# A change to a kernel

A Trainium2 kernel in Tile for eight cores. Each change is traced through the code before it is run; then its result is given, and at the end why.

## The inputs

From the reference program:

~~~python
D_MODEL = 1024
BATCH = 1
SEQ = 512
DEPTH = 1
SSD_INNER = D_MODEL
SSD_HEAD_DIM = 64
SSD_HEADS = SSD_INNER // SSD_HEAD_DIM
SSD_GROUPS = 4
SSD_STATE = 128
SSD_CHUNK = 128
SSD_CONV = 4
SSD_BC = SSD_GROUPS * SSD_STATE
SSD_CONV_CH = SSD_INNER + 2 * SSD_BC
DT_MIN = 0.001
DT_MAX = 0.1
ATT_HEAD_DIM = 64
ATT_HEADS = D_MODEL // 128
ATT_INNER = ATT_HEADS * ATT_HEAD_DIM
Q_BLOCK = 128
N_GROUPS = 4
EXPERTS_PER_GROUP = 4
N_EXPERTS = N_GROUPS * EXPERTS_PER_GROUP
TOP_K = 2
EXPERT_FF = D_MODEL // 2
IN_SIZES = (SSD_INNER, SSD_CONV_CH, SSD_HEADS, ATT_INNER, ATT_INNER, ATT_INNER, ATT_HEADS, D_MODEL, D_MODEL)
N_IN = sum(IN_SIZES)
N_MOD = 6
DEEPNORM_ALPHA = (2 * DEPTH) ** 0.25
DEEPNORM_BETA = (8 * DEPTH) ** -0.25
LN_EPS = 1e-5
kernel_name = 'hybrid_ssd_fox_hmoe_deepnorm_adaln'
~~~

The reference program's inputs, by name, type and shape, before any split over the cores:

~~~text
x: bfloat16 [1, 512, 1024]
c: bfloat16 [1, 1024]
w_mod: bfloat16 [1, 1024, 6144]
b_mod: bfloat16 [1, 6144]
w_in: bfloat16 [1, 1024, 6680]
conv_w: bfloat16 [1, 4, 2048]
conv_b: bfloat16 [1, 2048]
dt_bias: bfloat16 [1, 16]
a_log: bfloat16 [1, 16]
d_skip: bfloat16 [1, 16]
ssd_norm_w: bfloat16 [1, 1024]
forget_b: bfloat16 [1, 8]
w_ssd_o: bfloat16 [1, 1024, 1024]
w_att_o: bfloat16 [1, 512, 1024]
w_o: bfloat16 [1, 1024, 1024]
ln1_g: bfloat16 [1, 1024]
ln1_b: bfloat16 [1, 1024]
w_router_group: bfloat16 [1, 1024, 4]
b_router_group: bfloat16 [1, 4]
w_router_expert: bfloat16 [1, 1024, 16]
b_router_expert: bfloat16 [1, 16]
w_gate: bfloat16 [1, 16, 1024, 512]
w_up: bfloat16 [1, 16, 1024, 512]
w_down: bfloat16 [1, 16, 512, 1024]
ln2_g: bfloat16 [1, 1024]
ln2_b: bfloat16 [1, 1024]
~~~

## The kernel

This version passes the check below. Parts that the changes do not touch are left out, as marked.

~~~python
import numpy as np
import concourse.bass as bass
from concourse import mybir
from concourse.libnrt import PhysicalAddress, get_dma_mask_from_physical, logical_to_physical_core_id
_BF = mybir.dt.bfloat16
_F32 = mybir.dt.float32
_I32 = mybir.dt.int32
_AF = mybir.ActivationFunctionType
_OP = mybir.AluOpType
_AX = mybir.AxisListType
_ALPHA = float(2.0 ** 0.25)
_EPS = 1e-5
_G = [list(range(8))]
_ALL8 = ("core_a", "core_b", "hbm")
def input_shard_spec():
    return {
        "x": (None, _ALL8, None),
        "dt_bias": (None, _ALL8),
        "a_log": (None, _ALL8),
        "d_skip": (None, _ALL8),
        "forget_b": (None, _ALL8),
    }
def _constants(nc):
    import ml_dtypes
    i = np.arange(128)
    ident = np.eye(128)
    triu = (i[:, None] <= i[None, :]).astype(np.float32)
    before = ((i[:, None] < i[None, :]) & (i[:, None] // 64 == i[None, :] // 64)).astype(np.float32)
    iota1 = np.tile(np.arange(1, 65)[None, :], (128, 1))
    neg = np.where(i[None, :] > i[:, None], -1e30, 0.0)
    return nc.inline_tensor(np.concatenate([ident, neg, before, iota1, triu], 1).astype(ml_dtypes.bfloat16), name="cb16")
def kernel(tc, ins, outs, dbg=None):
    nc = tc.nc
    pe, dve, act, pool, sp = nc.tensor, nc.vector, nc.scalar, nc.gpsimd, nc.sync
    cb_d = _constants(nc)
    with tc.sbuf_pool(name="sb", bufs=1) as sb, tc.psum_pool(name="ps", bufs=1) as ps, \
# ... lines 37 to 42 left out
        def T(shape, dt, name):
            tag = share.get(name, name)
            seen[name] = seen.get(name, -1) + 1
            return sb.tile(list(shape), dt, name=f"{name}_{seen[name]}", tag=tag)
        nps = [0]
        def P(shape, dt, tag, bufs):
            nps[0] += 1
            return ps.tile(list(shape), dt, name=f"{tag}{nps[0]}", tag=tag, bufs=bufs)
        def PM(shape, dt=_F32):
            return P(shape, dt, "m", 4)
        def PT(shape, dt=_BF):
            return P(shape, dt, "t", 2)
        def PS(shape, dt=_F32):
            return P(shape, dt, "s", 2)
        def D(name, ap):
            if dbg is not None:
                dbg(tc, name, ap)
        def after(dma, ins):
            tc.add_manual_dep(dma.ins, ins.ins.name, mybir.DependencyInfo(mybir.DependencyClass.Sync, mybir.DependencyReason.DATA),
                              reason="load pacing")
            return dma
        xs = T([64, 1024], _BF, "xs")
        sp.dma_start(out=xs[:], in_=ins["x"][0])
        cb = T([128, 960], _BF, "cb")
        act.dma_start(out=cb[:, 0:128], in_=cb_d[:, 0:128])
        c8 = T([8, 128], _BF, "c8")
        act.dma_start(out=c8[:], in_=ins["c"][0].rearrange("(k p) -> k p", p=128))
        identb, negb, beforeb = (cb[:, j * 128:j * 128 + 128] for j in range(3))
        iota1, triub, onesb, triones = cb[:, 384:448], cb[:, 448:576], cb[:, 576:704], cb[:, 448:960]
        wm1 = T([128, 8, 256], _BF, "wm1")
        wm2 = T([128, 8, 512], _BF, "wm2")
        wmd = ins["w_mod"][0].rearrange("(k p) n -> p k n", p=128)
        bm6 = T([6, 128], _BF, "bm6")
        pv = T([24, 128], _BF, "pv")
# ... lines 77 to 79 left out
        pg = pid // 2
        win = ins["w_in"][0].rearrange("(k p) n -> p k n", p=128)
        w_vfd = T([128, 8, 68], _BF, "w_vfd")
        w_xbc = T([128, 2, 8, 128], _BF, "w_xbc")
        sp.dma_start(out=wm1[:], in_=wmd[:, :, bass.ds(pid * 256, 256)])
        bmd = ins["b_mod"][0].rearrange("(k p) -> k p", p=128)
        sp.dma_start(out=bm6[0:2, :], in_=bmd[bass.ds(pid * 2, 2), :])
        sp.dma_start(out=bm6[2:6, :], in_=bmd[bass.ds(pid * 4 + 16, 4), :])
        sp.dma_start(out=w_xbc[:, 1], in_=win[:, :, bass.ds(pid % 2 * 512 + pg * 128 + 2048, 128)])
        wr = T([128, 8, 20], _BF, "wr")
        sp.dma_start(out=wr[:, :, 0:4], in_=ins["w_router_group"][0].rearrange("(k p) n -> p k n", p=128))
        sp.dma_start(out=wr[:, :, 4:20], in_=ins["w_router_expert"][0].rearrange("(k p) n -> p k n", p=128))
        rb = T([4, 20], _BF, "rb")
        dve.memset(rb[:], 0.0)
        sp.dma_start(out=rb[3:4, 0:4], in_=ins["b_router_group"][:, :])
        sp.dma_start(out=rb[3:4, 4:20], in_=ins["b_router_expert"][:, :])
        sm = T([128, 7], _BF, "sm")
        act.preload_act_table_set("natural_log_exp_and_others")
# ... lines 98 to 100 left out
        onesw = T([128, 512], _BF, "onesw")
        pool.memset(onesw[:], 1.0)
        u0 = T([128, 515], _BF, "u0")
        pool.memset(u0[:, 0:3], 0.0)
        hA = T([128, 8, 8, 64], _BF, "hA")
        mods = T([128, 8, 2], _F32, "mods")
        mods2 = T([128, 8, 4], _F32, "mods2")
        BC2 = T([128, 2, 512], _BF, "BC2")
        cc0 = tc.collective(replica_groups=_G, shared_outs=[hA[:], mods[:], mods2[:], BC2[:]], sems=5)
        cc = cc0.__enter__()
        pida = pool.partition_id()
        pga_ = pida // 2
        cv = T([10, 128], _BF, "cv")
        cwd, cbd_ = ins["conv_w"][0], ins["conv_b"]
        for j, off in enumerate((pida * 128, pida % 2 * 512 + pga_ * 128 + 1024)):
            pool.dma_start(out=cv[4 * j:4 * j + 4, :], in_=cwd[:, bass.ds(off, 128)])
            pool.dma_start(out=cv[8 + j:9 + j, :], in_=cbd_[:, bass.ds(off, 128)])
        def warm(n, tag="s"):
            w_ = P([128, 512], _F32, tag, 2)
            for _ in range(n):
                pe.matmul(w_[:], onesw[:, 0:128], onesw[:], start=True, stop=True)
# ... lines 122 to 127 left out
        act.activation(rs[:], mv[:, 1:2], _AF.Ln, bias=eps[0:64, 0:1])
        act.activation(rs[:], rs[:], _AF.Exp, scale=-0.5)
        warm(4)
        pc = PT([128, 8])
        pe.transpose(pc[:], c8[:], identb[0:8, 0:8])
        cT = T([128, 8], _F32, "cT")
        dve.tensor_copy(cT[:], pc[:])
        ca = T([128, 8], _F32, "ca")
        act.activation(ca[:], cT[:], _AF.Abs)
        act.activation(ca[:], ca[:], _AF.Exp, scale=-1.0)
        nx = T([64, 1024], _BF, "nx")
        dve.tensor_scalar(nx[:], xs[:], mv[:, 0:1], rs[:], _OP.subtract, _OP.mult)
        cn = T([128, 8], _F32, "cn")
        dve.scalar_tensor_tensor(cn[:], cT[:], 0.0, ca[:], _OP.is_ge, _OP.max)
# ... lines 142 to 145 left out
        dve.tensor_tensor(cs[:], cn[:], ca[:], _OP.mult)
        warm(4)
        pnx = PT([128, 8, 64])
        for k in range(8):
            pe.transpose(pnx[:, k, :], nx[:, k * 128:k * 128 + 128], identb[0:64, 0:64])
        nT = T([128, 8, 64], _BF, "nT")
        dve.tensor_copy(nT[:], pnx[:])
        rep_ = "R p k t -> S p R k t"
        inc0 = cc.remote_dma_broadcast_einops(hA[:, :, 0:4], nT[:, 0:4], remote_sem=cc.sems[0], repeat=rep_)
        pbm = PT([128, 8])
        pe.transpose(pbm[:, 0:6], bm6[:], identb[0:6, 0:6])
        bmT = T([128, 6], _F32, "bmT")
        dve.tensor_copy(bmT[:], pbm[:, 0:6])
        def gemv(w, n, j0):
            pm = P([128, n], _F32, "t" if j0 else "s", 2)
            for k in range(8):
                for t in range(n):
                    pe.matmul(pm[:, t:t + 1], w[:, k, t * 128:t * 128 + 128], cs[:, k:k + 1], start=k == 0 and t == 0, stop=k == 7, skip_group_check=True)
            mine = T([128, n], _F32, f"mine{j0}")
            dve.tensor_tensor(mine[:], pm[:], bmT[:, j0:j0 + n], _OP.add)
            return mine
        mine = gemv(wm1, 2, 0)
        inc1 = cc.remote_dma_broadcast_einops(mods[:], mine[:], remote_sem=cc.sems[1], repeat="R p f -> S p R f")
        inc4 = cc.remote_dma_broadcast_einops(hA[:, :, 4:8], nT[:, 4:8], remote_sem=cc.sems[4], repeat=rep_)
        tick = T([1, 2], _F32, "tick")
        sent = pool.memset(tick[:], 0.0)
        after(sp.dma_start(out=w_xbc[:, 0], in_=win[:, :, bass.ds(pid * 128 + 1024, 128)]), sent)
        pool.memset(cb[:, 576:960], 1.0)
        pool.memset(onesf, 1.0)
        pool.tensor_copy(identf, identb)
        for h in range(2):
            pool.tensor_tensor(pairf[:, h * 64:h * 64 + 64], identf[:, 0:64], identf[:, 64:128], _OP.add)
        pool.tensor_scalar(pairf, pairf, 1.0 / 1024, None, _OP.mult)
        cc.wait_inc(cc.sems[1], inc1, acquire=[mods[:]])
        cc.wait_inc(cc.sems[0], inc0, acquire=[hA[:, :, 0:4]])
        for j, nm in enumerate(("ssd_norm_w", "ln1_g", "ln1_b")):
            pool.dma_start(out=pv[8 * j:8 * j + 8, :], in_=ins[nm][0].rearrange("(k p) -> k p", p=128))
        m16, m32 = mods[:].rearrange("p r f -> p (r f)"), mods2[:].rearrange("p r f -> p (r f)")
        sh1 = m16[:, 0:8]
        pxx = PT([128, 8, 64])
        for k in range(8):
            pe.transpose(pxx[:, k, :], xs[:, k * 128:k * 128 + 128], identb[0:64, 0:64])
        axT = T([128, 8, 64], _F32, "axT")
        act.activation(axT[:], pxx[:], _AF.Copy, scale=_ALPHA)
        warm(10)
        sc1p = T([128, 8], _F32, "sc1p")
        dve.tensor_scalar(sc1p[:], m16[:, 8:16], 1.0, None, _OP.add)
        hT = T([128, 8, 512], _BF, "hT")
        for k in range(8):
            if k == 4:
                cc.wait_inc(cc.sems[4], inc4, acquire=[hA[:, :, 4:8]])
            o = hT[:, k, :].rearrange("p (r t) -> p r t", r=8)
            if k % 3 == 2:
                act.activation(o, hA[:, :, k, :], _AF.Identity, bias=sh1[:, k:k + 1], scale=sc1p[:, k:k + 1])
            else:
                dve.tensor_scalar(o, hA[:, :, k, :], sc1p[:, k:k + 1], sh1[:, k:k + 1], _OP.mult, _OP.add)
        D("hT", hT[:])
        pcv = PT([128, 16])
        pe.transpose(pcv[:, 0:10], cv[:], identb[0:10, 0:10])
        cvT = T([128, 10], _F32, "cvT")
# ... lines 206 to 210 left out
        sp.dma_start(out=w_vfd[:, :, 0:64], in_=win[:, :, bass.ds(pid * 64 + 4112, 64)])
        sp.dma_start(out=w_vfd[:, :, 64:65], in_=win[:, :, bass.ds(pid + 4624, 1)])
        sp.dma_start(out=w_vfd[:, :, 65:67], in_=win[:, :, bass.ds(pid * 2 + 3072, 2)])
        for j, nm in enumerate(("dt_bias", "a_log", "d_skip", "forget_b")):
            sp.dma_start(out=sm[:, 2 * j:min(2 * j + 2, 7)], in_=ins[nm][0].partition_broadcast(128))
        sp.dma_start(out=cb[:, 128:576], in_=cb_d[:, 128:576])
        w_qk = T([128, 8, 128], _BF, "w_qk")
        sp.dma_start(out=w_qk[:, :, 0:64], in_=win[:, :, bass.ds(pid * 64 + 3088, 64)])
        sp.dma_start(out=w_qk[:, :, 64:128], in_=win[:, :, bass.ds(pid * 64 + 3600, 64)])
        w_z = T([128, 8, 128], _BF, "w_z")
        sp.dma_start(out=w_z[:], in_=win[:, :, bass.ds(pid * 128, 128)])
        w_g = T([128, 8, 256], _BF, "w_g")
        sp.dma_start(out=w_g[:], in_=win[:, :, bass.ds(pid * 256 + 4632, 256)])
        wg, wu, wd = [], [], []
        def load_expert(e, part, gate=None):
            t, n, shp, lst = (("wg", "w_gate", [128, 8, 512], wg), ("wu", "w_up", [128, 8, 512], wu),
                              ("wd", "w_down", [128, 4, 1024], wd))[part]
            lst.append(T(shp, _BF, f"{t}{e}"))
            d = sp.dma_start(out=lst[e][:], in_=ins[n][0, bass.ds(pid * 2 + e, 1)].rearrange("o (k p) n -> p (o k) n", p=128))
            if gate is not None:
                after(d, gate)
        def proj(w, p=None, ks=range(8)):
            p = PM([128, 512]) if p is None else p
            for k in ks:
                pe.matmul(p[:], w[:, k, :], hT[:, k, :], start=k == 0, stop=k == 7, skip_group_check=True)
            return p
        pBC = proj(w_xbc[:, 1])
        bcv = T([128, 512], _F32, "bcv")
# ... lines 239 to 254 left out
        dve.tensor_scalar(dsk[:], identb, sf[:], None, _OP.mult)
        act.activation(u0[:, 3:515], px[:], _AF.Copy)
        def silu(v, j):
            th = T([128, 512], _F32, f"th{j}")
            act.activation(th[:], v[:], _AF.Tanh)
            o = T([128, 512], _BF, f"s{j}")
            dve.scalar_tensor_tensor(o[:], th[:], 1.0, v[:], _OP.add, _OP.mult)
            return o
        BC = silu(bcv, 1)
        pool.tensor_copy(triuf, triub)
        pool.tensor_tensor(strictf, onesf, triuf, _OP.subtract)
        for arm in tc.SwitchCoreId([mybir.EngineType.Pool]):
            rank = arm.logical % 8
            for r in (rank ^ 1, rank):
# ... lines 269 to 271 left out
                assert mask == 0xffff
                cc.remote_dma(BC2[:, rank % 2], BC[:], remote_sem=cc.sems[3], pid=dst.pnc, routing_id=dst.rid, dma_engine_mask=mask)
        sentb = pool.memset(tick[:], 0.0)
        after(sp.dma_start(out=wm2[:], in_=wmd[:, :, bass.ds(pid * 512 + 2048, 512)]), sentb)
        pvf = PM([128, 4, 67])
        for c in range(4):
            for k in range(8):
                pe.matmul(pvf[:, c, :], hT[:, k, c * 128:c * 128 + 128], w_vfd[:, k, 0:67], start=k == 0, stop=k == 7)
        ppv = PT([128, 24])
        pe.transpose(ppv[:], pv[:], identb[0:24, 0:24])
        pcn = PM([128, 512])
# ... lines 283 to 287 left out
        b3 = [128, 4, 3]
        dve.tensor_tensor(spx[:], pvf[:, :, 64:67], sgn[:].unsqueeze(1).to_broadcast(b3), _OP.mult)
        dve.tensor_tensor(spx[:], spx[:], sbi[:].unsqueeze(1).to_broadcast(b3), _OP.add)
        act.preload_act_table_set("natural_log_exp_and_others")
        act.activation(spa[:], spx[:], _AF.Abs)
        act.activation(spa[:], spa[:], _AF.Exp, scale=-1.0)
        act.activation(spa[:], spa[:], _AF.Ln, bias=1.0)
        act.preload_act_table_set("exp_and_others")
        vt = T([128, 4, 64], _BF, "vt")
        dve.tensor_copy(vt[:], pvf[:, :, 0:64])
        xcv = T([128, 512], _F32, "xcv")
        dve.tensor_scalar(xcv[:], pcn[:], cvT[:, 8:9], None, _OP.add)
        dve.scalar_tensor_tensor(spl[:], spx[:], 0.0, spa[:], _OP.max, _OP.add)
        ax = T([128, 4, 3], _F32, "ax")
        dve.tensor_copy(ax[:, :, 0:1], spl[:, :, 0:1])
        dve.scalar_tensor_tensor(ax[:, :, 1:3], spl[:, :, 1:3], -1.0, nA[:].unsqueeze(1).to_broadcast([128, 4, 2]), _OP.mult, _OP.mult)
        ahl = T([128, 2, 4, 3], _BF, "ahl")
        dve.tensor_copy(ahl[:, 0], ax[:])
        dve.tensor_tensor(ahl[:, 1], ax[:], ahl[:, 0], _OP.subtract)
        dt = spl[:, :, 1:3]
        a8 = ax[:].rearrange("p c h -> p (c h)")
        pvT = T([128, 3, 8], _F32, "pvT")
        dve.tensor_copy(pvT[:].rearrange("p a b -> p (a b)"), ppv[:])
        g1, b1 = pvT[:, 1, :], pvT[:, 2, :]
        xT = silu(xcv, 0)
        pqk = proj(w_qk)
        qT = T([64, 512], _BF, "qT")
        kT = T([64, 512], _BF, "kT")
        act.activation(qT[:], pqk[0:64, :], _AF.Copy, scale=0.125)
        dve.tensor_copy(kT[:], pqk[64:128, :])
        cc.wait_inc(cc.sems[3], 32, acquire=[BC2[:]])
        bT, cTt = BC2[:, 0], BC2[:, 1]
        pa = PS([128, 36])
        pe.matmul(pa[:, 0:12], strictf, a8, start=True, stop=True)
        pe.matmul(pa[:, 12:24], onesf, a8, start=True, stop=True)
        pe.matmul(pa[:, 24:36], triuf, a8, start=True, stop=True)
        pa_ = pa[:].rearrange("p (q c h) -> p q c h", q=3, c=4)
        ea = T([128, 2, 4, 2], _F32, "ea")
        act.activation(ea[:], pa_[:, 0:2, :, 1:3], _AF.Exp)
        nac = T([128, 4, 2], _F32, "nac")
        dve.tensor_scalar(nac[:], pa_[:, 2, :, 1:3], -1.0, None, _OP.mult)
        w2 = T([128, 4, 2], _F32, "w2")
        dve.tensor_tensor(w2[:], dt, ea[:, 0], _OP.mult)
        pAs, eA, dc, cw, mh = [], [], [], [], []
        for h in range(2):
            pA = PM([128, 4, 128])
            for c in range(4):
                for q in range(2):
                    pe.matmul(pA[:, c, :], ahl[:, q, c, h + 1:h + 2].to_broadcast([128, 128]), triub, start=c == 0 and q == 0, stop=False,
                              skip_group_check=True)
            pAs.append(pA)
            eA.append(T([128, 384], _BF, f"eA{h}"))
            act.activation(eA[h][:], pA[:, 1:4, :].rearrange("p c l -> p (c l)"), _AF.Exp)
            cw.append(T([128, 384], _BF, f"cw{h}"))
            pool.tensor_tensor(cw[h][:], eA[h][:], cTt[:, 128:512], _OP.mult)
        def diagonals(t, r, ks):
            for k in ks:
                pool.tensor_scalar(t[:, k, :], identb, r(k), None, _OP.mult)
        dg1 = T([128, 8, 128], _BF, "dg1")
        diagonals(dg1, lambda k: g1[:, k:k + 1], range(8))
        pbt = PT([128, 4, 128])
        for c in range(3):
            pe.transpose(pbt[:, c, :], bT[:, c * 128:c * 128 + 128], identb)
        pxt = PT([128, 4, 128])
        for c in range(4):
            pe.transpose(pxt[:, c, :], xT[:, c * 128:c * 128 + 128], identb)
        pcb = PS([128, 4, 128])
        for c in range(4):
            pe.matmul(pcb[:, c, :], bT[:, c * 128:c * 128 + 128], cTt[:, c * 128:c * 128 + 128], start=True, stop=True)
        pz = proj(w_z, None, range(1))
        for h in range(2):
            pe.matmul(pAs[h][:], negb, identb.unsqueeze(1).to_broadcast([128, 4, 128]), start=False, stop=True, skip_group_check=True)
        bt = T([128, 3, 128], _BF, "bt")
        act.activation(bt[:], pbt[:, 0:3, :], _AF.Copy)
        xd = T([128, 4, 2, 64], _BF, "xd")
        xw = T([128, 4, 2, 64], _BF, "xw")
        def scale_x(o, w):
            dve.tensor_tensor(o[:].rearrange("p c h d -> p c h d"), pxt[:].rearrange("p c (h d) -> p c h d", h=2),
                              w.unsqueeze(3).to_broadcast([128, 4, 2, 64]), _OP.mult)
        for h in range(2):
            dc.append(T([128, 4, 128], _BF, f"dc{h}"))
            for c in range(4):
                act.activation(dc[h][:, c, :], pAs[h][:, c, :], _AF.Exp, bias=nac[:, c, h:h + 1])
        scale_x(xw, w2[:])
        scale_x(xd, dt)
        mh.append(T([128, 4, 128], _BF, "mh0"))
        dve.tensor_tensor(mh[0][:], dc[0][:], pcb[:], _OP.mult)
        pst = PS([128, 3, 128])
        for c in range(3):
            pe.matmul(pst[:, c, :], bt[:, c, :], xw[:, c].rearrange("p h d -> p (h d)"), start=True, stop=True)
        proj(w_z, pz, range(1, 8))
        mine2 = gemv(wm2, 4, 2)
        inc2 = cc.remote_dma_broadcast_einops(mods2[:], mine2[:], remote_sem=cc.sems[2], repeat="R p f -> S p R f")
        sent2 = pool.memset(tick[:], 0.0)
        wso = T([128, 8, 1024], _BF, "wso")
        sp.dma_start(out=wso[:], in_=ins["w_ssd_o"][0].rearrange("(k p) n -> p k n", p=128))
        wao = T([128, 4, 1024], _BF, "wao")
        after(sp.dma_start(out=wao[:], in_=ins["w_att_o"][0].rearrange("(p j) n -> p j n", j=4)), sent2)
        wo = T([128, 8, 1024], _BF, "wo")
        wod = ins["w_o"][0].rearrange("(k p) n -> p k n", p=128)
        prev = T([128, 3, 128], _BF, "prev")
        dve.tensor_copy(prev[:, 0, :], pst[:, 0, :])
        for c in (1, 2):
            for h in range(2):
                dve.scalar_tensor_tensor(prev[:, c, h * 64:h * 64 + 64], prev[:, c - 1, h * 64:h * 64 + 64],
                                         ea[:, 1, c, h:h + 1], pst[:, c, h * 64:h * 64 + 64], _OP.mult, _OP.add)
        mh.append(T([128, 4, 128], _BF, "mh1"))
        dve.tensor_tensor(mh[1][:], dc[1][:], pcb[:], _OP.mult)
        thz = T([128, 512], _F32, "thz")
        act.activation(thz[:], pz[:], _AF.Tanh, scale=0.5)
        zz = T([128, 512], _F32, "zz")
        dve.scalar_tensor_tensor(zz[:], thz[:], 1.0, pz[:], _OP.add, _OP.mult)
        cc.wait_inc(cc.sems[2], inc2, acquire=[mods2[:]])
        cc0.__exit__(None, None, None)
        pSs, prs, diags = {}, {}, {}
        def att_scores(q):
            hi = q * 128 + 128
            pS = PM([128, 512])
            pe.matmul(pS[:, 0:hi], qT[:, hi - 128:hi], kT[:, 0:hi], start=True, stop=False, skip_group_check=True)
            for c in range(q + 1):
                for p in range(2):
                    pe.matmul(pS[:, c * 128:hi], ahl[:, p, c, 0:1].to_broadcast([128, 128]), triones[:, 0:hi - c * 128],
                              start=False, stop=False, skip_group_check=True)
            pe.matmul(pS[:, hi - 128:hi], identb, negb, start=False, stop=True, skip_group_check=True)
            pSs[q] = pS
        def att_soft(q):
            hi = q * 128 + 128
            pS = pSs[q]
            nm = T([128, 1], _F32, f"nm{q}")
            last = dve.tensor_reduce(nm[:], pS[:, 0:hi], _AX.X, _OP.max, negate=True)
            su = T([128, 1], _F32, f"su{q}")
            pr = T([128, 512], _BF, f"pr{q}")
            act.activation(pr[:, 0:hi], pS[:, 0:hi], _AF.Exp, bias=nm[:], accum_out=su[:])
            prs[q] = pr, su
            return last
        def att_diag(q):
            pr, su = prs[q]
            dve.reciprocal(su[:], su[:])
            diags[q] = T([128, 128], _BF, f"di{q}")
            dve.tensor_scalar(diags[q][:], identb, su[:], None, _OP.mult)
        po = [None]
        def att_out(q):
            pr, di = prs[q][0], diags[q]
            pp = P([128, 4, 128], _F32, "t", 2)
            for k in range(q + 1):
                pe.matmul(pp[:, k, :], pr[:, k * 128:k * 128 + 128], di[:], start=True, stop=True)
            pT = T([128, 4, 128], _BF, f"pT{q}")
            act.activation(pT[:, 0:q + 1, :], pp[:, 0:q + 1, :], _AF.Copy)
            return pT
        def att_pv(q, pT):
            hi = q * 128 + 128
            if po[0] is None:
                po[0] = PS([64, 512])
            for k in range(q + 1):
                pe.matmul(po[0][:, hi - 128:hi], vt[:, k, :], pT[:, k, :], start=k == 0, stop=k == q)
        att_scores(3)
        att_soft(3)
        py = PM([128, 512])
        pe.matmul(py[:], dsk[:], xT[:], start=True, stop=False, skip_group_check=True)
        for h in range(2):
            for c in range(4):
                o = py[h * 64:h * 64 + 64, c * 128:c * 128 + 128]
                pe.matmul(o, xd[:, c, h, :], mh[h][:, c, :], start=False, stop=c == 0, skip_group_check=True)
                if c:
                    pe.matmul(o, prev[:, c - 1, h * 64:h * 64 + 64], cw[h][:, c * 128 - 128:c * 128], start=False, stop=True,
                              skip_group_check=True)
        att_scores(2)
        gg = T([128, 512], _BF, "gg")
        dve.tensor_tensor(gg[:], zz[:], py[:], _OP.mult)
        D("gg", gg[:])
        iotaF = T([128, 32, 16], _BF, "iotaF")
        pool.tensor_copy(iotaF[:], iota1[:, 0:32].unsqueeze(2).to_broadcast([128, 32, 16]))
        gR2 = T([128, 8, 2, 64], _BF, "gR2")
        gsR, gaR = (gR2[:, 4 * j:4 * j + 4].rearrange("p r j t -> p (r j) t") for j in range(2))
        gR = T([128, 8, 64], _BF, "gR")
        oR = T([128, 4, 64], _BF, "oR")
        cc2 = tc.collective(replica_groups=_G, shared_outs=[gR[:], gR2[:], oR[:]], sems=3)
        cc = cc2.__enter__()
        ex = "R p (S t) -> S p R t"
        i0 = cc.remote_dma_broadcast_einops(gR[:], gg[:], remote_sem=cc.sems[0], rearrange=ex)
        after(sp.dma_start(out=wo[:, 0:4], in_=wod[:, 0:4]), att_soft(2))
        att_scores(1)
        att_soft(1)
        att_scores(0)
        att_soft(0)
        for q in (3, 2, 1, 0):
            att_diag(q)
        gt1h = T([128, 8], _F32, "gt1h")
        dve.tensor_scalar(gt1h[:], m32[:, 0:8], 1.0, 0.5, _OP.add, _OP.mult)
        gt2b = T([128, 8], _BF, "gt2b")
        dve.tensor_scalar(gt2b[:], m32[:, 24:32], 1.0, None, _OP.add)
        R4 = T([128, 8, 6], _F32, "R4")
        dve.tensor_scalar(R4[:, :, 2], m32[:, 16:24], 1.0, None, _OP.add)
        dve.tensor_tensor(R4[:, :, 0], R4[:, :, 2], g1, _OP.mult)
        dve.tensor_tensor(R4[:, :, 1], R4[:, :, 2], b1, _OP.mult)
        dve.tensor_copy(R4[:, :, 3], m32[:, 8:16])
        dve.tensor_copy(R4[:, :, 4], g1)
        dve.tensor_copy(R4[:, :, 5], b1)
        R4b = T([128, 8, 6], _BF, "R4b")
        dve.tensor_copy(R4b[:], R4[:])
        WR = T([128, 8, 20], _BF, "WR")
        dve.tensor_tensor(WR[:], wr[:], R4[:, :, 0:1].to_broadcast([128, 8, 20]), _OP.mult)
        WM = T([128, 8, 6], _BF, "WM")
        dve.memset(WM[:, :, 0], 1.0 / 1024)
        dve.tensor_scalar(WM[:, :, 1], g1, 1.0 / 1024, None, _OP.mult)
        dve.scalar_tensor_tensor(WM[:, :, 2], g1, 2.0 / 1024, b1, _OP.mult, _OP.mult)
        dve.scalar_tensor_tensor(WM[:, :, 3], g1, 1.0 / 1024, g1, _OP.mult, _OP.mult)
        dve.tensor_scalar(WM[:, :, 4], b1, 1.0 / 1024, None, _OP.mult)
        dve.scalar_tensor_tensor(WM[:, :, 5], b1, 1.0 / 1024, b1, _OP.mult, _OP.mult)
        dgG = T([128, 8, 128], _BF, "dgG")
        def rGS(k):
            return R4[:, k, 0:1]
        diagonals(dgG, rGS, range(2))
        pgs = proj(w_g[:, :, 0:128])
        pT3 = att_out(3)
        tgs = T([128, 512], _BF, "tgs")
        act.activation(tgs[:], pgs[:], _AF.Tanh, scale=0.5)
        i1 = cc.remote_dma_broadcast_einops(gR2[:, :, 0], tgs[:], remote_sem=cc.sems[1], rearrange=ex)
        after(sp.dma_start(out=wo[:, 4:6], in_=wod[:, 4:6]), pool.memset(tick[:], 0.0))
        diagonals(dgG, rGS, range(2, 6))
        pT2 = att_out(2)
        cc.wait_inc(cc.sems[0], i0, acquire=[gR[:]])
        sq = T([128, 8, 64], _BF, "sq")
        dve.tensor_tensor(sq[:], gR[:], gR[:], _OP.mult)
        gRw = T([128, 8, 64], _BF, "gRw")
        dve.tensor_tensor(gRw[:], gR[:], pvT[:, 0, :].unsqueeze(2).to_broadcast([128, 8, 64]), _OP.mult)
        pga = PM([128, 512])
        def ga(ks):
            for k in ks:
                pe.matmul(pga[:], w_g[:, k, 128:256], hT[:, k, :], start=k == 0, stop=k == 7)
        ga(range(5))
        pT1 = att_out(1)
        att_pv(3, pT3)
        ga(range(5, 8))
        tga = T([128, 512], _BF, "tga")
        act.activation(tga[:], pga[:], _AF.Tanh, scale=0.5)
        pT0 = att_out(0)
        att_pv(2, pT2)
        att_pv(1, pT1)
        att_pv(0, pT0)
        oT = T([64, 512], _BF, "oT")
        dve.tensor_copy(oT[:], po[0][:])
        D("oT", oT[:])
        act.preload_act_table_set("natural_log_exp_and_others")
        i1 += cc.remote_dma_broadcast_einops(gR2[:, :, 1], tga[:], remote_sem=cc.sems[1], rearrange=ex)
        i2 = cc.remote_dma_broadcast_einops(oR[:], oT[:], remote_sem=cc.sems[2],
                                            rearrange="R (i j) (S t) -> S (R i) j t", sizes={"j": 4})
        after(sp.dma_start(out=wo[:, 6:8], in_=wod[:, 6:8]), pool.memset(tick[:], 0.0))
        diagonals(dgG, rGS, range(6, 8))
        cc.wait_inc(cc.sems[1], i1, acquire=[gR2[:]])
        pss = PS([128, 64])
        for k in range(8):
            pe.matmul(pss[:], onesb, sq[:, k, :], start=k == 0, stop=k == 7)
        rr = T([128, 64], _F32, "rr")
        act.activation(rr[:], pss[:], _AF.Ln, scale=1.0 / 1024, bias=eps[:, 1:2])
        act.activation(rr[:], rr[:], _AF.Exp, scale=-0.5)
        gsr = T([128, 8, 64], _F32, "gsr")
        dve.scalar_tensor_tensor(gsr[:], gsR, 1.0, rr[:].unsqueeze(1).to_broadcast([128, 8, 64]), _OP.add, _OP.mult)
        gy = T([128, 8, 64], _BF, "gy")
        for h in range(2):
            pys = PM([128, 4, 64])
            for d in range(4):
                for k in range(8):
                    pe.matmul(pys[:, d, :], wso[:, k, (4 * h + d) * 128:(4 * h + d) * 128 + 128], gRw[:, k, :], start=k == 0, stop=k == 7)
            dve.tensor_tensor(gy[:, 4 * h:4 * h + 4], gsr[:, 4 * h:4 * h + 4], pys[:], _OP.mult)
        cc.wait_inc(cc.sems[2], i2, acquire=[oR[:]])
        cc2.__exit__(None, None, None)
        oRg = T([128, 1], _BF, "oRg")
# ... lines 556 to 559 left out
        for d in range(8):
            for k in range(4):
                pe.matmul(pya[d // 4][:, d % 4, :], wao[:, k, d * 128:d * 128 + 128], oR[:, k, :], start=k == 0, stop=k == 3)
        pk = PS([128, 32])
        for k in range(8):
            pe.matmul(pk[:, 0:6], onesb, WM[:, k, :], start=k == 0, stop=k == 7)
        K6 = T([128, 6], _F32, "K6")
        act.activation(K6[:], pk[:, 0:6], _AF.Copy)
        ma = T([128, 8, 64], _BF, "ma")
        mg = T([128, 8, 64], _BF, "mg")
        for d in range(2):
            q = slice(4 * d, 4 * d + 4)
            dve.scalar_tensor_tensor(ma[:, q], gaR[:, q], 1.0, pya[d][:], _OP.add, _OP.mult)
            dve.tensor_tensor(mg[:, q], gy[:, q], ma[:, q], _OP.add)
        KC = T([128, 3], _F32, "KC")
        dve.tensor_scalar(KC[:, 2:3], K6[:, 4:5], -1.0, None, _OP.mult)
        dve.tensor_scalar(KC[:, 0:1], K6[:, 4:5], -2.0, None, _OP.mult)
        dve.scalar_tensor_tensor(KC[:, 1:2], K6[:, 4:5], K6[:, 4:5], K6[:, 5:6], _OP.mult, _OP.subtract)
        cof = T([128, 10], _F32, "cof")
        dve.memset(cof[:, 4:8], 0.0)
        pyo = [PM([128, n, 64]) for n in (4, 2, 2)]
        def ypart(d):
            return pyo[0][:, d, :] if d < 4 else pyo[d // 2 - 1][:, d % 2, :]
        rb16 = T([128, 8, 64], _BF, "rb16")
        rq = T([128, 8, 64], _BF, "rq")
        rt = T([128, 2, 64], _F32, "rt")
        for kh in range(2):
            for d in range(8):
                for k in range(4 * kh, 4 * kh + 4):
                    pe.matmul(ypart(d), wo[:, k, d * 128:d * 128 + 128], mg[:, k, :], start=d in (0, 4, 6) and k == 0,
                              stop=k == 7, skip_group_check=True)
        def residual(ds):
            for d in ds:
                dve.scalar_tensor_tensor(rb16[:, d], ypart(d), gt1h[:, d:d + 1], axT[:, d], _OP.mult, _OP.add)
        residual(range(4))
        for d in (4, 5):
            act.activation(rt[:, d - 4], ypart(d), _AF.Copy, scale=gt1h[:, d:d + 1])
        pool.tensor_tensor(rb16[:, 4:6], rt[:], axT[:, 4:6], _OP.add)
        residual(range(6, 8))
        for q in (slice(0, 4), slice(6, 8)):
            act.activation(rq[:, q], rb16[:, q], _AF.Square)
        pool.tensor_tensor(rq[:, 4:6], rb16[:, 4:6], rb16[:, 4:6], _OP.mult)
        row6 = T([6, 1024], _BF, "row6")
        prw = PS([4, 20])
        for k in range(8):
            pe.matmul(prw[:], R4b[:, k, 0:4], wr[:, k, :], start=k == 0, stop=k == 7)
        RW = T([4, 20], _F32, "RW")
        dve.tensor_tensor(RW[:], prw[:], rb[:], _OP.add)
        prows = []
        for half in range(2):
            prow = PT([6, 4, 128], _F32)
            for k in range(4):
                pe.matmul(prow[:, k, :], R4b[:, half * 4 + k, :], identb, start=True, stop=True)
            prows.append(prow)
        D("r", rb16[:])
        pmo = PS([128, 4])
        pmq = PS([128, 4])
        for dst, src in ((pmo, rb16), (pmq, rq)):
            for k in (0, 1, 2, 3, 6, 7, 4, 5):
                for half in range(2):
                    pe.matmul(dst[half * 64:half * 64 + 64, :], src[:, k, :], WM[:, k, 0:4], start=k == 0, stop=k == 5)
        plg = PS([128, 20])
        ph = PM([128, 512])
        for k in range(8):
            for half in range(2):
                pe.matmul(plg[half * 64:half * 64 + 64, :], rb16[:, k, :], WR[:, k, :], start=k == 0, stop=False,
                          skip_group_check=True)
        def spread(dst, dgm):
            for half in range(2):
                for k in range(4):
                    pe.matmul(dst[half * 64:half * 64 + 64, k * 128:k * 128 + 128], rb16[:, half * 4 + k, :],
                              dgm[:, half * 4 + k, :], start=k == 0, stop=False, skip_group_check=True)
        spread(ph, dgG)
        pg2 = [PM([128, 4, 128]) for _ in range(2)]
        for kk in range(8):
            pe.matmul(pg2[kk // 4][:, kk % 4, :], gt2b[:, kk:kk + 1].to_broadcast([128, 128]), identb, start=True, stop=True)
        wt = PM([128, 512])
        for _ in range(2):
            pe.matmul(wt[:], onesw[:, 0:128], onesw[:], start=True, stop=True)
        pcf = P([128, 128], _F32, "t", 2)
        act.activation(row6[:, 0:512], prows[0][:].rearrange("p k d -> p (k d)"), _AF.Copy)
        M = T([128, 4], _F32, "M")
        dve.tensor_copy(M[:], pmo[:])
        V = T([128, 16], _F32, "V")
        m1 = M[:, 0:1]
        cen = T([128, 3], _F32, "cen")
        dve.scalar_tensor_tensor(cen[:], K6[:, 1:4], m1, M[:, 1:4], _OP.mult, _OP.subtract)
        dve.scalar_tensor_tensor(V[:, 0:1], m1, m1, pmq[:, 0:1], _OP.mult, _OP.subtract)
        e1, e2 = T([128, 1], _F32, "e1"), T([128, 1], _F32, "e2")
        rs1 = T([128, 1], _F32, "rs1")
        pr12 = T([128, 1], _F32, "pr12")
        act.activation(e1[:], V[:, 0:1], _AF.Ln, scale=-1.0, bias=eps[:, 0:1])
        act.activation(rs1[:], e1[:], _AF.Exp, scale=-0.5)
        act.activation(cof[:, 1:2], e1[:], _AF.Exp, scale=0.5)
        dve.tensor_tensor(V[:, 1:2], M[:, 3:4], cen[:, 2:3], _OP.subtract)
        dve.tensor_tensor(V[:, 2:3], cen[:, 0:1], cen[:, 0:1], _OP.mult)
        dve.scalar_tensor_tensor(V[:, 2:3], V[:, 1:2], m1, V[:, 2:3], _OP.mult, _OP.add)
        dve.tensor_tensor(V[:, 2:3], V[:, 2:3], pmq[:, 3:4], _OP.subtract)
        dve.scalar_tensor_tensor(V[:, 4:5], cen[:, 0:1], KC[:, 0:1], cen[:, 1:2], _OP.mult, _OP.add)
        dve.scalar_tensor_tensor(V[:, 5:6], V[:, 2:3], rs1[:], V[:, 4:5], _OP.mult, _OP.add)
        dve.scalar_tensor_tensor(V[:, 6:7], V[:, 5:6], rs1[:], KC[:, 1:2], _OP.mult, _OP.add)
        dve.tensor_scalar(V[:, 8:9], e1[:], 0.5, None, _OP.mult)
        dve.tensor_scalar(V[:, 9:10], e1[:], -0.5, None, _OP.mult)
        act.activation(e2[:], V[:, 6:7], _AF.Ln, scale=-1.0, bias=eps[:, 0:1])
        act.activation(cof[:, 3:4], e2[:], _AF.Exp, scale=0.5, bias=V[:, 8:9])
        act.activation(pr12[:], e2[:], _AF.Exp, scale=-0.5, bias=V[:, 9:10])
        act.activation(row6[:, 512:1024], prows[1][:].rearrange("p k d -> p (k d)"), _AF.Copy)
        dve.scalar_tensor_tensor(cof[:, 2:3], cof[:, 1:2], KC[:, 2:3], cen[:, 0:1], _OP.mult, _OP.add)
        dve.tensor_scalar(cof[:, 0:1], m1, -1.0, None, _OP.mult)
# ... lines 669 to 673 left out
        cfT = T([4, 128], _BF, "cfT")
        act.activation(cfT[:], cfTf[:], _AF.Copy)
        dve.tensor_copy(cof[:, 8:9], cof[:, 0:1])
        dve.tensor_copy(cof[:, 9:10], cof[:, 1:2])
        cfT6 = T([6, 128], _BF, "cfT6")
        h2 = T([128, 512], _BF, "h2")
        pe.matmul(plg[:], cfTf[:], RW[:], start=False, stop=True, skip_group_check=True)
        def rank_rows(dst, cf_, n):
            for half in range(2):
                hp = slice(half * 64, half * 64 + 64)
                pe.matmul(dst[hp, :], cf_[0:n, hp], row6[0:n, half * 512:half * 512 + 512], start=False, stop=True,
                          skip_group_check=True)
# ... lines 686 to 713 left out
        C = 32
# ... lines 715 to 720 left out
        cc = cc5.__enter__()
        hi = []
# ... lines 723 to 760 left out
        def swiglu(pg_, pu_, o, f2):
            th_ = T([128, 2, 256], _F32, f"eth{f2}")
            act.activation(th_[:], pg_[:], _AF.Tanh, scale=0.5)
            dve.scalar_tensor_tensor(th_[:], th_[:], 1.0, pg_[:], _OP.add, _OP.mult)
            dve.tensor_tensor(o, th_[:], pu_[:], _OP.mult)
        def slots(e, k):
            return hs[:, k // 2, :, k % 2, e * 32:e * 32 + 32].rearrange("p r (h c) -> p h r c", h=2)
        def up0():
            pp = [[PM([128, 2, 256]) for _ in range(2)] for _ in range(2)]
            for p in range(4):
                cc.wait_inc(cc.sems[p], hi[p], acquire=[hs[:, p]])
                for f2 in range(2):
                    for w in range(2):
# ... lines 774 to 780 left out
        def up(e, f2):
            pg_, pu_ = PM([128, 2, 256]), PM([128, 2, 256])
            for w, o in ((wg[e], pg_), (wu[e], pu_)):
                for f in range(2):
                    fs = (2 * f2 + f) * 128
                    for k in range(8):
                        pe.matmul(o[:, f, :], w[:, k, fs:fs + 128], slots(e, k), start=k == 0, stop=k == 7)
            swiglu(pg_, pu_, hids[e][:, 2 * f2:2 * f2 + 2, :], f2)
# ... lines 789 to 810 left out
        XF = T([128, 2, 8, 256], _BF, "XF")
        pool.memset(XF[:], 0.0)
        Y = T([128, 4, 1024], _BF, "Y")
        rc = T([128, 4, 1024], _BF, "rc")
        cc3 = tc.collective(replica_groups=_G, shared_outs=[rc[:]], sems=5)
        cc = cc3.__enter__()
        inc = []
        def send(t, c):
            inc.append((t, c, cc.remote_dma_broadcast_einops(rc[:, t, c], Y[:, t, c], remote_sem=cc.sems[len(inc)],
                                                             rearrange="R (S c) f -> S (R c) f", sizes={"S": 8})))
# ... lines 821 to 841 left out
        def split_x1a():
            dve.tensor_copy(x1h[:, 0], x1a[:])
            dve.tensor_tensor(x1h[:, 1], x1a[:], x1h[:, 0], _OP.subtract)
# ... lines 845 to 900 left out
        for n, (t, cols, total) in enumerate(inc):
            cc.wait_inc(cc.sems[n], total, acquire=[rc[:, t, cols]])
            for c in range(2):
                for half in range(cols.start // 512, cols.stop // 512):
# ... lines 905 to 927 left out
        cc = cc4.__enter__()
        NE = 8
# ... lines 930 to 945 left out
        for c in range(2):
            cc.wait_inc(cc.sems[c], 8 * NE, acquire=[XF[:, c]])
            for half in range(2):
                (sp if half else act).dma_start(out=od[half, c], in_=XF[half * 64:half * 64 + 64, c])
        cc4.__exit__(None, None, None)
~~~

## The check

Each version is built for the chip and then run in the instruction-level simulator with its race detector on. The run must end, and the outputs must be finite and agree with the reference within bounds. A version can fail by a data race, a semaphore race, a deadlock, NaN or inf, wrong values, a read of memory that it has not written, or a refusal by the build. The simulator fills memory that was never written with NaN and refuses most reads of bytes that still belong to an earlier tile. Tile gives a tile its slot at its first write; tiles of one tag take their slots in the order in which the code first writes them, while other ready work may be reordered; a deadlock over slots is found when the kernel is built.

## Change 1, to the kernel above

~~~diff
--- before.py
+++ after.py
@@ -161,10 +161,12 @@
             for k in range(8):
                 for t in range(n):
                     pe.matmul(pm[:, t:t + 1], w[:, k, t * 128:t * 128 + 128], cs[:, k:k + 1], start=k == 0 and t == 0, stop=k == 7, skip_group_check=True)
+            return pm
+        def biased(pm, n, j0):
             mine = T([128, n], _F32, f"mine{j0}")
             dve.tensor_tensor(mine[:], pm[:], bmT[:, j0:j0 + n], _OP.add)
             return mine
-        mine = gemv(wm1, 2, 0)
+        mine = biased(gemv(wm1, 2, 0), 2, 0)
         inc1 = cc.remote_dma_broadcast_einops(mods[:], mine[:], remote_sem=cc.sems[1], repeat="R p f -> S p R f")
         inc4 = cc.remote_dma_broadcast_einops(hA[:, :, 4:8], nT[:, 4:8], remote_sem=cc.sems[4], repeat=rep_)
         tick = T([1, 2], _F32, "tick")
@@ -311,10 +313,11 @@
         g1, b1 = pvT[:, 1, :], pvT[:, 2, :]
         xT = silu(xcv, 0)
         pqk = proj(w_qk)
-        qT = T([64, 512], _BF, "qT")
-        kT = T([64, 512], _BF, "kT")
-        act.activation(qT[:], pqk[0:64, :], _AF.Copy, scale=0.125)
-        dve.tensor_copy(kT[:], pqk[64:128, :])
+        qT = T([66, 512], _BF, "qT")
+        kT = T([66, 512], _BF, "kT")
+        pool.memset(qT[64:66], 1.0)
+        act.activation(qT[0:64], pqk[0:64, :], _AF.Copy, scale=0.125)
+        dve.tensor_copy(kT[0:64], pqk[64:128, :])
         cc.wait_inc(cc.sems[3], 32, acquire=[BC2[:]])
         bT, cTt = BC2[:, 0], BC2[:, 1]
         pa = PS([128, 36])
@@ -376,15 +379,13 @@
         for c in range(3):
             pe.matmul(pst[:, c, :], bt[:, c, :], xw[:, c].rearrange("p h d -> p (h d)"), start=True, stop=True)
         proj(w_z, pz, range(1, 8))
-        mine2 = gemv(wm2, 4, 2)
-        inc2 = cc.remote_dma_broadcast_einops(mods2[:], mine2[:], remote_sem=cc.sems[2], repeat="R p f -> S p R f")
-        sent2 = pool.memset(tick[:], 0.0)
-        wso = T([128, 8, 1024], _BF, "wso")
-        sp.dma_start(out=wso[:], in_=ins["w_ssd_o"][0].rearrange("(k p) n -> p k n", p=128))
-        wao = T([128, 4, 1024], _BF, "wao")
-        after(sp.dma_start(out=wao[:], in_=ins["w_att_o"][0].rearrange("(p j) n -> p j n", j=4)), sent2)
-        wo = T([128, 8, 1024], _BF, "wo")
-        wod = ins["w_o"][0].rearrange("(k p) n -> p k n", p=128)
+        pcum = PT([128, 512], _F32)
+        for c in range(4):
+            for p in range(2):
+                pe.matmul(pcum[64:66, c * 128:512], ahl[:, p, c, 0:1].to_broadcast([128, 2]), triones[:, 0:512 - c * 128],
+                          start=c == 0 and p == 0, stop=c == 3 and p == 1, skip_group_check=True)
+        act.activation(kT[64:66], pcum[64:66, :], _AF.Copy)
+        pm2 = gemv(wm2, 4, 2)
         prev = T([128, 3, 128], _BF, "prev")
         dve.tensor_copy(prev[:, 0, :], pst[:, 0, :])
         for c in (1, 2):
@@ -395,6 +396,16 @@
         dve.tensor_tensor(mh[1][:], dc[1][:], pcb[:], _OP.mult)
         thz = T([128, 512], _F32, "thz")
         act.activation(thz[:], pz[:], _AF.Tanh, scale=0.5)
+        mine2 = biased(pm2, 4, 2)
+        inc2 = cc.remote_dma_broadcast_einops(mods2[:], mine2[:], remote_sem=cc.sems[2], repeat="R p f -> S p R f")
+        sent2 = pool.memset(tick[:], 0.0)
+        wso = T([128, 8, 1024], _BF, "wso")
+        sp.dma_start(out=wso[:], in_=ins["w_ssd_o"][0].rearrange("(k p) n -> p k n", p=128))
+        wao = T([128, 4, 1024], _BF, "wao")
+        after(sp.dma_start(out=wao[:], in_=ins["w_att_o"][0].rearrange("(p j) n -> p j n", j=4)), sent2)
+        wo = T([128, 8, 1024], _BF, "wo")
+        wod = ins["w_o"][0].rearrange("(k p) n -> p k n", p=128)
+        dve.tensor_tensor(kT[64:65], pcum[64:65, :], kT[64:65], _OP.subtract)
         zz = T([128, 512], _F32, "zz")
         dve.scalar_tensor_tensor(zz[:], thz[:], 1.0, pz[:], _OP.add, _OP.mult)
         cc.wait_inc(cc.sems[2], inc2, acquire=[mods2[:]])
@@ -404,10 +415,6 @@
             hi = q * 128 + 128
             pS = PM([128, 512])
             pe.matmul(pS[:, 0:hi], qT[:, hi - 128:hi], kT[:, 0:hi], start=True, stop=False, skip_group_check=True)
-            for c in range(q + 1):
-                for p in range(2):
-                    pe.matmul(pS[:, c * 128:hi], ahl[:, p, c, 0:1].to_broadcast([128, 128]), triones[:, 0:hi - c * 128],
-                              start=False, stop=False, skip_group_check=True)
             pe.matmul(pS[:, hi - 128:hi], identb, negb, start=False, stop=True, skip_group_check=True)
             pSs[q] = pS
         def att_soft(q):
@@ -440,11 +447,12 @@
                 po[0] = PS([64, 512])
             for k in range(q + 1):
                 pe.matmul(po[0][:, hi - 128:hi], vt[:, k, :], pT[:, k, :], start=k == 0, stop=k == q)
-        att_scores(3)
-        att_soft(3)
         py = PM([128, 512])
         pe.matmul(py[:], dsk[:], xT[:], start=True, stop=False, skip_group_check=True)
         for h in range(2):
+            if h:
+                att_scores(3)
+                att_soft(3)
             for c in range(4):
                 o = py[h * 64:h * 64 + 64, c * 128:c * 128 + 128]
                 pe.matmul(o, xd[:, c, h, :], mh[h][:, c, :], start=False, stop=c == 0, skip_group_check=True)
@@ -465,7 +473,8 @@
         cc = cc2.__enter__()
         ex = "R p (S t) -> S p R t"
         i0 = cc.remote_dma_broadcast_einops(gR[:], gg[:], remote_sem=cc.sems[0], rearrange=ex)
-        after(sp.dma_start(out=wo[:, 0:4], in_=wod[:, 0:4]), att_soft(2))
+        sp.dma_start(out=wo[:, 0:2], in_=wod[:, 0:2])
+        att_soft(2)
         att_scores(1)
         att_soft(1)
         att_scores(0)
@@ -486,7 +495,8 @@
         R4b = T([128, 8, 6], _BF, "R4b")
         dve.tensor_copy(R4b[:], R4[:])
         WR = T([128, 8, 20], _BF, "WR")
-        dve.tensor_tensor(WR[:], wr[:], R4[:, :, 0:1].to_broadcast([128, 8, 20]), _OP.mult)
+        gate_ = dve.tensor_tensor(WR[:], wr[:], R4[:, :, 0:1].to_broadcast([128, 8, 20]), _OP.mult)
+        after(sp.dma_start(out=wo[:, 2:4], in_=wod[:, 2:4]), gate_)
         WM = T([128, 8, 6], _BF, "WM")
         dve.memset(WM[:, :, 0], 1.0 / 1024)
         dve.tensor_scalar(WM[:, :, 1], g1, 1.0 / 1024, None, _OP.mult)
@@ -503,7 +513,6 @@
         tgs = T([128, 512], _BF, "tgs")
         act.activation(tgs[:], pgs[:], _AF.Tanh, scale=0.5)
         i1 = cc.remote_dma_broadcast_einops(gR2[:, :, 0], tgs[:], remote_sem=cc.sems[1], rearrange=ex)
-        after(sp.dma_start(out=wo[:, 4:6], in_=wod[:, 4:6]), pool.memset(tick[:], 0.0))
         diagonals(dgG, rGS, range(2, 6))
         pT2 = att_out(2)
         cc.wait_inc(cc.sems[0], i0, acquire=[gR[:]])
@@ -526,13 +535,14 @@
         att_pv(1, pT1)
         att_pv(0, pT0)
         oT = T([64, 512], _BF, "oT")
-        dve.tensor_copy(oT[:], po[0][:])
+        oTc = dve.tensor_copy(oT[:], po[0][:])
+        for k in (4, 6):
+            after(sp.dma_start(out=wo[:, k:k + 2], in_=wod[:, k:k + 2]), oTc)
         D("oT", oT[:])
         act.preload_act_table_set("natural_log_exp_and_others")
         i1 += cc.remote_dma_broadcast_einops(gR2[:, :, 1], tga[:], remote_sem=cc.sems[1], rearrange=ex)
         i2 = cc.remote_dma_broadcast_einops(oR[:], oT[:], remote_sem=cc.sems[2],
                                             rearrange="R (i j) (S t) -> S (R i) j t", sizes={"j": 4})
-        after(sp.dma_start(out=wo[:, 6:8], in_=wod[:, 6:8]), pool.memset(tick[:], 0.0))
         diagonals(dgG, rGS, range(6, 8))
         cc.wait_inc(cc.sems[1], i1, acquire=[gR2[:]])
         pss = PS([128, 64])
@@ -583,9 +593,9 @@
         rb16 = T([128, 8, 64], _BF, "rb16")
         rq = T([128, 8, 64], _BF, "rq")
         rt = T([128, 2, 64], _F32, "rt")
-        for kh in range(2):
+        for ks in (range(4), range(4, 6), range(6, 8)):
             for d in range(8):
-                for k in range(4 * kh, 4 * kh + 4):
+                for k in ks:
                     pe.matmul(ypart(d), wo[:, k, d * 128:d * 128 + 128], mg[:, k, :], start=d in (0, 4, 6) and k == 0,
                               stop=k == 7, skip_group_check=True)
         def residual(ds):
~~~

### Trace

1. The hunks in diff order.
 (a) `gemv` now returns the PSUM tile. A new `biased(pm, n, j0)` adds `bmT` into `mine{j0}`.
 (b) `qT`, `kT` grow from 64 to 66 partitions. Pool memsets `qT[64:66]`, and the copies write `[0:64]`.
 (c) New PSUM tile `pcum` (tag "t", one 2 KiB bank), eight matmuls to partitions 64:66, ACT copy into `kT[64:66]`, then `pm2 = gemv(wm2, 4, 2)`.
 (d) `mine2`, `inc2`, `sent2`, `wso`, `wao`, `wo`, `wod` move behind `thz`. A DVE subtract rewrites `kT[64:65]`.
 (e) `att_scores` loses its bias matmuls.
 (f) `att_scores(3)` and `att_soft(3)` move between the h=0 and h=1 parts of `py`.
 (g) The `wo` loads become four pieces: 0:2 ungated, 2:4 after `WR`, 4:6 and 6:8 after the `oT` copy.
 (h) The `wo` matmul loop runs k in 0–3, 4–5, 6–7.

2. Split of `gemv`. First use: `biased(gemv(wm1, 2, 0), 2, 0)` gives the same matmuls, then `mine0 = pm + bmT[:, 0:2]`. Second use: `pm2` is `[128, 4]`, and `biased(pm2, 4, 2)` reads `bmT[:, 2:6]`. `bmT` has six columns. Name, shape and values agree.

3. Value of `pcum`. `triones = cb[:, 448:960]` is 128 columns of triu followed by 384 ones. At c=0 the columns are 0:512 with `triones[:, 0:512]`; at c=1 they are 128:512 with `[:, 0:384]`; at c=3 they are 384:512 with `[:, 0:128]`, pure triu. Column l of chunk 2 thus receives full sums of chunks 0 and 1 plus the triangular sum of chunk 2. The removed loop gave `pS[:, c * 128:hi]` exactly that for c ≤ q, and a chunk beyond q never touched a column below `hi`. The new row is the same vector for every q.

4. Does the start flag cover all later adds? The c=0, p=0 matmul has `start` and writes all 512 columns of partitions 64:66. The Trainium skill's PSUM page says such a matmul clears the bits of the bank on the written quadrants, then sets them for the written columns; the seven later ones add. One output row is 512 fp32, exactly a bank. Output start 64 is a legal column tile, and the stationary operand is `[128, 2]`. The last matmul alone carries stop, on columns 384:512; that page says `last_mm` has no observable effect, and the flags passed here set `skip_group_check=True`. Legal and complete.

5. Splitting into two bf16 rows. ACT writes `kT[64:66]` = bf16(cum) in both rows. Then `dve.tensor_tensor(kT[64:65], pcum[64:65, :], kT[64:65], _OP.subtract)` makes row 64 the remainder cum − hi; row 65 keeps hi. With both `qT` rows equal to 1.0, the K=66 product adds lo + hi. Is the sign kept? The old code added the sum with no minus, and this does too. Is precision enough? Two bf16 parts carry about 16 bits; for a cumulative sum of a few hundred the error is a few thousandths at most, in a softmax exponent whose attention weights are stored as bf16 anyway. PSUM accumulates fp32. Values hold.

6. Operand legality. DVE takes one PSUM input and one SBUF input, both starting at partition 64. In and out are the same element addresses, so there is no shifted overlap. ACT reads PSUM 64:66 and writes SBUF 64:66. The Pool memset touches SBUF only, and its start 64 is a quadrant start. The matmul operands `qT[:, hi-128:hi]` and `kT[:, 0:hi]` both start at partition 0 with 66 rows.

7. Is every row of `qT` and `kT` written before it is read? Rows 0:64 come from ACT and DVE, `qT` 64:66 from Pool, `kT` 64:66 from ACT, then 64 from DVE. The first `att_scores(3)` stands after the subtract in the code, so the read depends on all of these through the tile's access history. The moved score calls do not come earlier than that line. No unwritten byte is read.

8. Slots of tag "t" (2). Code order: `pbt`, `pxt`, `pcum`, `pm2`, then the `pp` of `att_out(3)`. `pcum` needs `pbt` released, whose only reader is the `bt` copy. `pst` already makes PE wait for `bt`, ahead of `pcum`. `pm2` needs another slot: `pxt` is read by `scale_x(xw, ...)` and `scale_x(xd, ...)`, both before it, whose inputs come from earlier PE and DVE work. `pp` for q=3 needs `pcum` or `pm2` free: their last readers are the subtract and `biased`. Does either reader wait on a later PE instruction? `biased` follows `mh[1]` in code order; that needs `dc[1]` and `pcb`, both earlier. No cycle arises.

9. Slots of tag "m" (4). Order now: `pqk`, `pA0`, `pA1`, `pz`, `py`, `pS3`, `pS2`, `pS1`, `pS0`. `py` takes `pqk`'s slot after the `qT`/`kT` copies. `pS3` needs `pA0`, freed by the `dc[0]` activations. `pS2` takes `pA1` after `dc[1]`; `pS1` takes `pz` after `thz` and `zz`. `pS0` needs `py` (read by `gg`) or `pS3` (read by `att_soft(3)`), and both are issued before it. Each release rests on earlier code.

10. Interleaving with `py`. `py` starts with the full `dsk` matmul. The h=0 matmuls write partitions 0:64, then `pS3` runs in another bank, then h=1 writes 64:128 with `start=False`. A `start` in `pS3`'s bank clears only that bank's bits, so the open sum in `py` survives.

11. The shortened score group: `start=True` on columns 0:hi, then `negb` adds on the last 128 columns. For q=0 that is 0:128 and 0:128; for q=3 it is 0:512 and 384:512. Columns below `hi - 128` get one overwrite only, which is right.

12. Moved collective work. `inc2` is assigned before `cc.wait_inc(cc.sems[2], inc2, ...)`, still inside `cc0`, and before `cc0.__exit__`. The semaphore and its count are unchanged. `sent2` still precedes `wao`'s gated load; `wod` and `wo` exist before the first `wo` DMA. Tag sharing lies in the left-out lines 37 to 42, so it cannot be followed there.

13. The `wo` loads: 0:2, 2:4, 4:6, 6:8 cover all eight blocks once. The gates are `gate_`, a DVE instruction, and `oTc`, a DVE copy; `after` receives such an instruction already in the old call on `att_soft(2)`. Could SP block on `oTc` while something before `oTc` needs a later SP load? `oTc` needs `po`, `vt`, `pT`; their loads are issued earlier. The waits dropped with the pacing memsets guard no bytes of `wo`, whose data waits come from the tile.

14. The `wo` matmul loop. For d=0, k runs 0–3, then 4–5, then 6–7; start at k=0 for d in 0, 4, 6 and stop at k=7. d=1, k=0 finds cleared bits and overwrites. Later passes add. The sum is the same.

15. Weighing. No fault followed to a failure. The riskiest new access is the in-place rewrite of `kT[64:65]` from `pcum`; it closes because the subtract stands before `att_scores(3)` and after the ACT copy, with row 65 left as the high part. The residual risk is unseen tag sharing for the moved weight tiles. The forecast is a pass.

Verdict before the run: it passes the check (chance of passing: 86 in 100).

### Result

The version passed the check.

## Why change 1 passed

A near version deadlocked:

~~~text
concourse.bass_interp.DeadlockException: Deadlock detected!
Tile s24_1539 (needed by I-1540, InstMatmult from kernel.py::383) is waiting for a slot of tag 's' of pool 'ps' (bufs=2); all of that tag's slots are held by s21_1501, s23_1528.
If the tiles on a line above must be live at the same time, raise bufs= for their tag or give some of them another tag.
Core 0, ins I-1541, InstMatmult from kernel.py::383 deadlocked waiting for instruction I-1540, InstMatmult from kernel.py::383 to start in instruction I-1541
Core 0, ins I-1542, InstMatmult from kernel.py::383 deadlocked waiting for instruction I-1541, InstMatmult from kernel.py::383 to start in instruction I-1542
[cut]
~~~

From that version to this one (the hunks that bear on the fault; 7 others are left out):

~~~diff
--- before.py
+++ after.py
@@ -162,8 +162,10 @@
                 for t in range(n):
                     pe.matmul(pm[:, t:t + 1], w[:, k, t * 128:t * 128 + 128], cs[:, k:k + 1], start=k == 0 and t == 0, stop=k == 7, skip_group_check=True)
+            return pm
+        def biased(pm, n, j0):
             mine = T([128, n], _F32, f"mine{j0}")
             dve.tensor_tensor(mine[:], pm[:], bmT[:, j0:j0 + n], _OP.add)
             return mine
-        mine = gemv(wm1, 2, 0)
+        mine = biased(gemv(wm1, 2, 0), 2, 0)
         inc1 = cc.remote_dma_broadcast_einops(mods[:], mine[:], remote_sem=cc.sems[1], repeat="R p f -> S p R f")
         inc4 = cc.remote_dma_broadcast_einops(hA[:, :, 4:8], nT[:, 4:8], remote_sem=cc.sems[4], repeat=rep_)
@@ -378,5 +380,5 @@
             pe.matmul(pst[:, c, :], bt[:, c, :], xw[:, c].rearrange("p h d -> p (h d)"), start=True, stop=True)
         proj(w_z, pz, range(1, 8))
-        pcum = PS([128, 512])
+        pcum = PT([128, 512], _F32)
         for c in range(4):
             for p in range(2):
@@ -384,13 +386,5 @@
                           start=c == 0 and p == 0, stop=c == 3 and p == 1, skip_group_check=True)
         act.activation(kT[64:66], pcum[64:66, :], _AF.Copy)
-        mine2 = gemv(wm2, 4, 2)
-        inc2 = cc.remote_dma_broadcast_einops(mods2[:], mine2[:], remote_sem=cc.sems[2], repeat="R p f -> S p R f")
-        sent2 = pool.memset(tick[:], 0.0)
-        wso = T([128, 8, 1024], _BF, "wso")
-        sp.dma_start(out=wso[:], in_=ins["w_ssd_o"][0].rearrange("(k p) n -> p k n", p=128))
-        wao = T([128, 4, 1024], _BF, "wao")
-        after(sp.dma_start(out=wao[:], in_=ins["w_att_o"][0].rearrange("(p j) n -> p j n", j=4)), sent2)
-        wo = T([128, 8, 1024], _BF, "wo")
-        wod = ins["w_o"][0].rearrange("(k p) n -> p k n", p=128)
+        pm2 = gemv(wm2, 4, 2)
         prev = T([128, 3, 128], _BF, "prev")
         dve.tensor_copy(prev[:, 0, :], pst[:, 0, :])
@@ -403,4 +397,13 @@
         thz = T([128, 512], _F32, "thz")
         act.activation(thz[:], pz[:], _AF.Tanh, scale=0.5)
+        mine2 = biased(pm2, 4, 2)
+        inc2 = cc.remote_dma_broadcast_einops(mods2[:], mine2[:], remote_sem=cc.sems[2], repeat="R p f -> S p R f")
+        sent2 = pool.memset(tick[:], 0.0)
+        wso = T([128, 8, 1024], _BF, "wso")
+        sp.dma_start(out=wso[:], in_=ins["w_ssd_o"][0].rearrange("(k p) n -> p k n", p=128))
+        wao = T([128, 4, 1024], _BF, "wao")
+        after(sp.dma_start(out=wao[:], in_=ins["w_att_o"][0].rearrange("(p j) n -> p j n", j=4)), sent2)
+        wo = T([128, 8, 1024], _BF, "wo")
+        wod = ins["w_o"][0].rearrange("(k p) n -> p k n", p=128)
         dve.tensor_tensor(kT[64:65], pcum[64:65, :], kT[64:65], _OP.subtract)
         zz = T([128, 512], _F32, "zz")
~~~

It holds because `pcum = PT([128, 512], _F32)` takes tag "t". Its two slots are then held by `pbt`, last read by the `bt` copy, and `pxt`, last read by the two `scale_x` calls. All these readers precede `pcum` and `pm2` in the code.

The near version had `pcum = PS([128, 512])`. Counting tile numbers back from `pcum` gives `pst`, `pz`, `pcb`, so s24 is `pcum`, s23 is `pst` and s21 is `pcb`. This agrees with the held slots in the message. `pst` is last read by `prev` and `pcb` by `mh[1]`, both written after `pcum`.

The message, cut, shows only PE waiting. The cycle is likely closed on DVE. The near `gemv` held the DVE add for `mine2`, ahead of `prev` and `mh[1]`, and that add needs gemv matmuls queued on PE behind `pcum`. The passing version also puts `biased(pm2, 4, 2)` after both readers. Either move alone is not run.

The rule, from the message and the code: a tile's first write needs a slot that is free or whose holder's last access, read or write, can run without that write. The deadlock is found in building, so nothing reaches a chip.

The trace in hindsight. The forecast was right. Step 8 decided it: the "t" slots free through `bt` and `scale_x`, both ahead of `pcum` and `pm2`, and `biased` follows `mh[1]`, which needs only earlier work. Recounted, that holds.



Step 15 put the main risk on the in-place rewrite of `kT[64:65]`; the near run shows one in the slot tag of `pcum` together with the place of the DVE add for `mine2`, which step 8 had already closed. The pass settles its doubt about unseen tag sharing (step 12, left-out lines) and the precision argument in step 5, which rested on an assumed size of the sums, within the check's bounds.

To carry over. When a change adds a PSUM tile, list the holders of its tag's slots and their last accesses, reads or writes, and check that at least one slot is free or has a last access that does not stand on an in-order engine behind work that needs the new tile's matmuls or ones queued on PE behind them.
